# A change to a kernel

A Trainium2 kernel in Tile. Each change is traced through the code before it is run; then its result is given, and at the end why.

## The inputs

From the reference program:

~~~python
D_MODEL = 1024
BATCH = 1
SEQ = 512
DEPTH = 1
D_RNN = D_MODEL // 2
N_RNN_BLOCKS = 8
RNN_BLOCK = D_RNN // N_RNN_BLOCKS
CONV_WIDTH = 4
CONV_LEFT = 2
LRU_C = 8.0
N_ATTN_HEADS = 8
HEAD_DIM = 64
D_ATTN = N_ATTN_HEADS * HEAD_DIM
DILATED_PATTERNS = ((128, 1), (512, 4), (2048, 16))
Q_BLOCK = 128
N_BUCKETS = 32
MAX_DISTANCE = 1024
D_MIX = D_RNN + D_ATTN
D_IN = 2 * D_RNN + 3 * D_ATTN
D_FF = 4 * D_MODEL
EPS = 1e-6
NEG_INF = -1e30
kernel_name = "hybrid_rglru_dilated_attn_block"
_drawn_inputs = setup_inputs
def setup_inputs(seed: int = 0) -> dict:
    key = jax.random.key(seed)
    ks = jax.random.split(key, 24)
    f32 = jnp.float32
    def nrm(k, shape, s):
        return jax.random.normal(k, shape, f32) * s
    def gain(k, shape):
        return 1.0 + 0.02 * jax.random.normal(k, shape, f32)
    def lam(k):
        u = jax.random.uniform(k, (DEPTH, D_RNN), f32, minval=0.9, maxval=0.999)
        s = u ** (1.0 / LRU_C)
        return jnp.log(s) - jnp.log1p(-s)
    return {
        "x": jax.random.normal(ks[0], (BATCH, SEQ, D_MODEL), f32),
        "attn_norm_g": gain(ks[1], (DEPTH, D_MODEL)),
        "w_in": nrm(ks[2], (DEPTH, D_MODEL, D_IN), D_MODEL ** -0.5),
        "conv_w": nrm(ks[3], (DEPTH, CONV_WIDTH, D_RNN), CONV_WIDTH ** -0.5),
        "conv_b": nrm(ks[4], (DEPTH, D_RNN), 0.01),
        "lru_wa_fwd": nrm(ks[5], (DEPTH, N_RNN_BLOCKS, RNN_BLOCK, RNN_BLOCK), RNN_BLOCK ** -0.5),
        "lru_ba_fwd": nrm(ks[6], (DEPTH, D_RNN), 0.01),
        "lru_wx_fwd": nrm(ks[7], (DEPTH, N_RNN_BLOCKS, RNN_BLOCK, RNN_BLOCK), RNN_BLOCK ** -0.5),
        "lru_bx_fwd": nrm(ks[8], (DEPTH, D_RNN), 0.01),
        "lru_lam_fwd": lam(ks[9]),
        "lru_wa_bwd": nrm(ks[10], (DEPTH, N_RNN_BLOCKS, RNN_BLOCK, RNN_BLOCK), RNN_BLOCK ** -0.5),
        "lru_ba_bwd": nrm(ks[11], (DEPTH, D_RNN), 0.01),
        "lru_wx_bwd": nrm(ks[12], (DEPTH, N_RNN_BLOCKS, RNN_BLOCK, RNN_BLOCK), RNN_BLOCK ** -0.5),
        "lru_bx_bwd": nrm(ks[13], (DEPTH, D_RNN), 0.01),
        "lru_lam_bwd": lam(ks[14]),
        "rel_bias": nrm(ks[15], (N_BUCKETS, N_ATTN_HEADS), 0.5),
        "norm_rnn_g": gain(ks[16], (DEPTH, D_RNN)),
        "norm_attn_g": gain(ks[17], (DEPTH, D_ATTN)),
        "w_out": nrm(ks[18], (DEPTH, D_MIX, D_MODEL), D_MIX ** -0.5),
        "mlp_norm_g": gain(ks[19], (DEPTH, D_MODEL)),
        "w_up": nrm(ks[20], (DEPTH, D_MODEL, D_FF), D_MODEL ** -0.5),
        "w_down": nrm(ks[21], (DEPTH, D_FF, D_MODEL), D_FF ** -0.5),
        "final_norm_g": gain(ks[22], (D_MODEL,)),
    }
def setup_inputs(seed=0):
    import zlib
    import numpy as np
    out = dict(_drawn_inputs(seed))
    spreads = {}
    factors = {'lru_ba_fwd': 41.056,
     'lru_bx_fwd': 31.713,
     'lru_ba_bwd': 41.651,
     'lru_bx_bwd': 30.773,
     'norm_rnn_g': 74.933,
     'norm_attn_g': 79.315,
     'mlp_norm_g': 14.172,
     'final_norm_g': 22.615}
    for name, (base, spread) in spreads.items():
        noise = np.random.default_rng([zlib.crc32(name.encode()), seed]).standard_normal(out[name].shape)
        drawn = base * np.exp(spread * noise) if base else spread * noise
        out[name] = __import__('jax').numpy.asarray(drawn.astype(out[name].dtype))
    for name, factor in factors.items():
        out[name] = (out[name] * factor).astype(out[name].dtype)
    return out
~~~

## The kernel

This version passes the check below. Parts that the changes do not touch are left out, as marked.

~~~python
import math
from collections import deque
from contextlib import ExitStack
import numpy as np
import concourse.bass as bass
import concourse.tile as tile
from concourse import mybir
from concourse._compat import with_exitstack
from concourse.masks import make_identity
FT = mybir.dt.float32
FR = mybir.dt.float32r
AF = mybir.ActivationFunctionType
OP = mybir.AluOpType
P = 128
S = 512
D = 1024
KD = D // P
NH = 8
DH = 64
NBUCK = 32
MAXD = 1024
PATTERNS = ((128, 1), (512, 4), (2048, 16))
EPS = 1e-6
LRU_C = 8.0
NEG = -1e30
DFF = 4096
NF = DFF // P
PRE = 6
SC = (20, 21, 22, 23, 24, 25, 26, 27, 40, 41, 43, 45, 47, 49, 51, 53)
HF = NF // 2
NQ = HF // 4
TH = S // 2
NL = 3
AC = 128
VEC = {}
# ... lines 36 to 41 left out
NVEC = _o
NB3 = 3 * NBUCK + 1
STEPS = (
    "n0 n1 n2 4:11 4:t1 n3 4:t2 4:21 4:22 4:t3 8:11 8:t1 4:t4 8:t2 8:21 8:22 8:t3 12:11 12:t1 8:t4 12:t2 12:22 12:t3 12:21 12:t4",
    "0:11 0:t1 0:21 0:t2 0:22 0:t3 8:11 8:t1 0:t4 8:t2 8:21 8:22 8:t3 12:11 12:t1 8:t4 12:t2 12:21 12:22 12:t3 4:11 4:t1 12:t4 4:t2 4:22 4:t3 4:21 4:t4")
QUADS = ((4, 8, 12), (0, 8, 12, 4))
ON_ACT = {(h, f, k) for h in range(2) for f in QUADS[h] if (h, f) != (0, 4) for k in ("21", "22", "t3", "t4")}
OSEQ = ("11", "s2", "s3", "s4", "21", "s1", "22")
def up_steps(h):
    return [("n", int(s[1:])) if s[0] == "n" else (s.split(":")[1], int(s.split(":")[0])) for s in STEPS[h].split()]
def up_quadrants(w, f):
    a = w[f:f + 4].reshape(2, 2, P, 2, S).transpose(3, 0, 2, 1, 4)
    w[f:f + 4] = a.reshape(4, P, 2 * S).copy()
# ... lines 55 to 75 left out
def bias_rows(a):
    b, last = a[:NBUCK], a[NBUCK:]
    return np.concatenate([b, b, last, np.zeros((NBUCK - 1, a.shape[1]), np.float32), last], axis=0)
@with_exitstack
def hybrid_kernel(ctx: ExitStack, tc, xw0, xw, xn, w_in, w_v, w_out, w_up, w_dn, gates, vecs, rel, onehot, fg, out):
    nc = tc.nc
    consts = ctx.enter_context(tc.tile_pool(name="consts", bufs=1))
    big = ctx.enter_context(tc.tile_pool(name="big", bufs=1))
    stream = ctx.enter_context(tc.tile_pool(name="stream", bufs=3))
    work = ctx.enter_context(tc.tile_pool(name="work", bufs=1))
    dram = ctx.enter_context(tc.tile_pool(name="dram", bufs=1, space=bass.MemoryType.DRAM))
    psum = ctx.enter_context(tc.tile_pool(name="psum", bufs=1, space=bass.MemoryType.PSUM))
    ctx.enter_context(tc.manual_schedule(engines={nc.tensor.engine, nc.scalar.engine, nc.vector.engine, nc.gpsimd.engine}))
    act = nc.scalar.activation
    stt = nc.vector.scalar_tensor_tensor
    NG = 48
    def g_(name, dt=FT, shape=(P, S)):
        return work.tile(list(shape), dt, name=name, tag="g", bufs=NG)
    def small(name, w):
        return work.tile([P, w], FT, name=name, tag="sm%d" % w, bufs=8)
    def ps_(name, tag):
        return psum.tile([P, S], FT, name=name, tag=tag, bufs={"pj": 4, "gs": 2, "et": 2}[tag])
    def f(t):
        return t.bitcast(FT)
    vt = consts.tile([P, NVEC], FT, name="vt")
    def vec(n, i):
        return vt[:, VEC[n] + i:VEC[n] + i + 1]
    ones = consts.tile([P, P], FT, name="ones")
    nc.vector.memset(ones, 1.0)
    epsb = consts.tile([P, 1], FT, name="epsb")
    nc.vector.memset(epsb, EPS)
    ident = consts.tile([P, P], FT, name="ident")
    make_identity(nc, ident)
    mhalf = consts.tile([P, 4], FT, name="mhalf")
    nc.gpsimd.memset(mhalf, -0.5)
    warm = consts.tile([P, 1], FT, name="warm")
    act(warm, epsb, AF.Exp)
    pwarm = ps_("pwarm", "et")
    for _ in range(8):
        nc.tensor.matmul(pwarm[:, :P], lhsT=ones, rhs=ones, start=True, stop=True)
    def softplus_consts():
        ts, tt = nc.gpsimd.tensor_scalar, nc.gpsimd.tensor_tensor
        lam = vt[:, VEC["lam"]:VEC["lam"] + 8]
        e8, sp, z, z2, pl = [small(n, 8) for n in ("e8", "sp8", "z8", "z28", "pl8")]
        cneg = consts.tile([P, 8], FT, name="cneg")
        chalf = consts.tile([P, 8], FT, name="chalf")
        stt(e8, lam, -1.0, lam, op0=OP.mult, op1=OP.max)
        nc.vector.tensor_scalar(sp, lam, -1.0, 0.0, op0=OP.mult, op1=OP.max)
        yield
        act(e8, e8, AF.Exp, scale=-1.0)
        yield
        nc.vector.tensor_scalar(z, e8, 2.0, None, op0=OP.add)
        nc.vector.reciprocal(z, z)
        tt(z, z, e8, op=OP.mult)
        tt(z2, z, z, op=OP.mult)
        ts(pl, z2, 1.0 / 19, 1.0 / 17, op0=OP.mult, op1=OP.add)
        for c in (15, 13, 11, 9, 7, 5, 3, 1):
            if c == 7:
                yield
            tt(pl, pl, z2, op=OP.mult)
            ts(pl, pl, 1.0 / c, None, op0=OP.add)
        tt(pl, pl, z, op=OP.mult)
        ts(pl, pl, 2.0, None, op0=OP.mult)
        tt(sp, pl, sp, op=OP.add)
        ts(cneg, sp, -LRU_C, None, op0=OP.mult)
        ts(chalf, sp, 0.5 * LRU_C, None, op0=OP.mult)
        yield cneg, chalf
    spc = softplus_consts()
    chunks = []
    chunks.extend([None] * 3)
    chunks.append(w_in[3])
    for kp in range(4):
        chunks.append(w_v[kp])
    for ct in range(4, 8):
        chunks.append(w_in[ct])
    for p in range(4):
        chunks.append(w_in[12 + p])
        chunks.append(w_in[8 + p])
    for n in range(2):
        for q in range(2):
            chunks.append(w_out[0, n, q])
    for n in OSEQ:
        chunks.append(("o", n))
    cu, cq, cd_ = {}, {}, []
    for h in range(2):
        for kind, f0 in up_steps(h):
            if kind == "n":
                cu[h, f0] = len(chunks)
                chunks.append(w_up[h * HF + f0])
            else:
                cq[h, f0, kind] = len(chunks)
                chunks.append((h, kind, f0, "u"))
        cd_.append(len(chunks))
        for a, b in (("11", "s1"), ("s2", "22"), ("s3", "21")):
            for q in range(NQ):
                chunks.extend([(h, a, q), (h, b, q)])
        chunks.extend([(h, "s4", q) for q in range(NQ)])
    C_V, C_G, C_QK, C_WO, C_WA, C_UP = 4, 8, 12, 20, 24, 31
    raws, splits = {}, {}
    st = {"rc": 0}
    def ublock(h, b, f):
        return w_up[h * HF + f + {"11": 0, "12": 1, "21": 2, "22": 3}[b]]
    def source(c):
        if not isinstance(c, tuple):
            return c
        if c[0] == "o":
            return oblock(c[1])
        return ublock(*c[:3]) if len(c) == 4 else wblock(*c)
    def oblock(b):
        return w_out[1, int(b[1]) - 1, int(b[0]) - 1]
    def wblock(h, b, q):
        return w_dn[h, int(b[1]) - 1, (int(b[0]) - 1) * NQ + q]
    plain = deque(i for i, c in enumerate(chunks) if c is not None and not (isinstance(c, tuple) and c[1][0] in "st"))
    def emit_dma():
        if plain:
            i = plain.popleft()
            r = stream.tile([P, 1024], FT, name="wraw", tag="wraw", bufs=3)
            nc.sync.dma_start(r, source(chunks[i]))
            raws[i] = r
    held, swap = {}, {}
    ON_DVE = (7, 8, 9)
    for (h, f0, kind), i in cq.items():
        if kind == "11" and (h, f0) != (0, 4):
            swap[i], swap[i + 1] = i + 1, i
    def conv_hi(i):
        if i < len(chunks):
            i = swap.get(i, i)
            hi = stream.tile([P, 1024], FR, name="whi", tag="whi", bufs=4)
            if i in ON_DVE:
                nc.vector.tensor_copy(hi, raws[i])
            else:
                act(hi, raws[i], AF.Copy)
            splits[i] = (hi,)
    def conv_lo(i):
        if i < len(chunks):
            i = swap.get(i, i)
            r = raws.pop(i)
            lo = stream.tile([P, 1024], FR, name="wlo", tag="wlo", bufs=4)
            nc.vector.tensor_tensor(lo, r, f(splits[i][0]), op=OP.subtract)
            splits[i] += (lo,)
            c = chunks[i]
            if isinstance(c, tuple) and c[0] == "o":
                if c[1][0] != "s":
                    emit_dma()
            elif isinstance(c, tuple) and len(c) == 4:
                h, kind, f0 = c[:3]
                if kind == "t1" and cq[h, f0, "t2"] not in raws:
                    nc.gpsimd.dma_start(r, ublock(h, "22", f0), accum_op=OP.add)
                    raws[cq[h, f0, "t2"]] = r
                elif kind == "22":
                    t = raws[cq[h, f0, "t3"]]
                    nc.vector.tensor_tensor(t, t, r, op=OP.add)
                elif kind in ("t2", "21"):
                    held[kind] = r
                    if len(held) == 2:
                        t = held.pop("t2")
                        nc.vector.tensor_tensor(t, t, held.pop("21"), op=OP.add)
                        raws[cq[h, f0, "t4"]] = t
                        emit_dma()
                if kind in ("11", "22"):
                    emit_dma()
            elif isinstance(c, tuple) and c[1][0] == "s":
                nxt = {"s1": ("s2", "22"), "s2": ("s4", "21")}.get(c[1])
                if nxt:
                    nc.gpsimd.dma_start(r, wblock(c[0], nxt[1], c[2]), accum_op=OP.add)
                    raws[cd_[c[0]] + {"s2": 2 * NQ + 2 * c[2], "s4": 6 * NQ + c[2]}[nxt[0]]] = r
            else:
                emit_dma()
    def feed(c, k):
        if k == 2:
            conv_hi(c + 3)
        elif k == 4:
            conv_lo(c + 3)
    def feed_q(c, k):
        if k == 1:
            conv_hi(c + 3)
        elif k == 5:
            conv_lo(c + 3)
    def mm3(o, a, b, first, last, on=False):
        nc.tensor.matmul(o, lhsT=a[0], rhs=b[0], start=bool(first), stop=False, skip_group_check=on)
        nc.tensor.matmul(o, lhsT=a[0], rhs=b[1], start=False, stop=False, skip_group_check=on)
        nc.tensor.matmul(o, lhsT=a[1], rhs=b[0], start=False, stop=bool(last), skip_group_check=on)
    gwr = {}
    def gate_load(t):
        gwr[t] = g_("gwr", shape=(P, 4 * DH))
        nc.sync.dma_start(gwr[t], gates[t])
    h_hi = big.tile([P, KD, S], FR, name="h_hi", tag="bigA")
    h_lo = big.tile([P, KD, S], FR, name="h_lo", tag="bigB")
    XW, XG = S + 3 * P, S + KD
    xwt, w3 = [], []
    for k in range(KD):
        if 4 <= k < 7:
            xwt.append(stream.tile([P, 1024], FT, name="wraw", tag="wraw", bufs=3)[:, :XW])
        else:
            xwt.append(work.tile([P, 1024], FT, name="tw", tag="tw", bufs=4)[:, :XW if k else XG + 3 * P])
        if k == 0:
            nc.sync.dma_start(xwt[0][:, :XG], xw0[:, :XG])
            nc.sync.dma_start(xwt[0][:, XG:], xw0[:, XG:])
        else:
            nc.sync.dma_start(xwt[k], xw[k - 1])
        if k == 6:
            nc.sync.dma_start(vt, vecs)
    ag = consts.tile([P, KD], FT, name="ag")
    nc.gpsimd.tensor_copy(ag, xwt[0][:, S:XG])
    sqx = {}
    def cvx(k):
        x, w = xwt[k][:, :S], xwt[k][:, S if k else XG:]
        g = ag[:, k:k + 1] if k else xwt[0][:, S:S + 1]
        hi, lo = g_("w3h", FR), g_("w3l", FR)
        if k < 2:
            c = (2 * P, 3 * P)[k]
            act(h_hi[:, k, :c], x[:, :c], AF.Copy, scale=g)
            nc.vector.tensor_scalar(h_hi[:, k, c:], x[:, c:], g, None, op0=OP.mult)
            if k == 0:
                nc.vector.tensor_copy(hi[:, :2 * P], w[:, :2 * P])
                act(hi[:, 2 * P:3 * P], w[:, 2 * P:], AF.Copy)
            else:
                nc.vector.tensor_copy(hi[:, :3 * P], w)
        else:
            act(h_hi[:, k, :], x, AF.Copy, scale=g)
            act(hi[:, :3 * P], w, AF.Copy)
        stt(h_lo[:, k, :], x, g, f(h_hi)[:, k, :], op0=OP.mult, op1=OP.subtract)
        nc.vector.tensor_tensor(lo[:, :3 * P], w, f(hi)[:, :3 * P], op=OP.subtract)
        w3.append((hi, lo))
    def sq(k):
        sqx[k] = g_("sqx")
        act(sqx[k], xwt[k][:, :S], AF.Square)
    def addsq(k):
        nc.vector.tensor_tensor(sqx[0], sqx[0], sqx.pop(k), op=OP.add)
    cvx(0)
    sq(0)
    for k in range(1, KD):
        cvx(k)
        if 5 <= k < 7:
            next(spc)
        sq(k)
        if k >= 2:
            addsq(k - 1)
    emit_dma()
    for t in range(4):
        gate_load(t)
    emit_dma()
    addsq(7)
    emit_dma()
    def hk(k):
        return (h_hi[:, k, :], h_lo[:, k, :])
    def wk(c, k):
        if c < 3:
            return tuple(t[:, c * P:(c + 1) * P] for t in w3[k])
        hi, lo = splits[c]
        return (hi[:, k * P:(k + 1) * P], lo[:, k * P:(k + 1) * P])
    def fan(t, c, n, w):
        base = t[:, c:c + 1]
        return bass.AP(tensor=base.tensor, offset=base.offset, ap=[base.ap[0]] + ([[1, n]] if n > 1 else []) + [[0, w]])
    def rows_of(cols, tag):
        pr = ps_("prow", tag)
        for tt in range(4):
            nc.tensor.transpose(pr[:, tt * P:(tt + 1) * P], cols(tt), ident)
        return pr
    def rstd_cols(ssc, n):
        v = small("rv", 4)
        nc.vector.tensor_scalar(v, ssc, 1.0 / n, EPS, op0=OP.mult, op1=OP.add)
        r = consts.tile([P, 4], FT, name="rcol_%d" % st["rc"])
        st["rc"] += 1
        nc.gpsimd.tensor_tensor(r, v, mhalf, op=OP.pow)
        return r
    def row_tile(cols, tag):
        pr = rows_of(lambda tt: fan(cols, tt, 1, P), tag)
        r = g_("rrow")
        act(r, pr, AF.Copy)
        return r
    def col_sums(ss, tag):
        pc = ps_("pcs", tag)
        for tt in range(4):
            nc.tensor.matmul(pc[:, tt:tt + 1], lhsT=ss[:, tt * P:(tt + 1) * P], rhs=ones[:, 0:1], start=True, stop=True)
        return pc[:, 0:4]
    def turned(ss, tag):
        pc = ps_("pcs", tag)
        for tt in range(4):
            nc.tensor.transpose(pc[:, tt * P:(tt + 1) * P], ss[:, tt * P:(tt + 1) * P], ident)
        return pc
    def row_sums(pc):
        c = small("cs", 4)
        nc.vector.tensor_reduce(c, pc.rearrange("p (t c) -> p t c", t=4), axis=mybir.AxisListType.X, op=OP.add)
        return c
    pxr = {t: ps_("pxr", "pj") for t in range(3)}
    for k in range(KD):
        if k < 2:
# ... lines 364 to 371 left out
    relt = consts.tile([NB3, P], FT, name="relt")
    oht = [work.tile([NB3, S], FT, name="oht", tag="g", bufs=NG) for _ in range(2)]
    nbd = dram.tile([NH, 2 * S], FT, name="nbd")
    ohr = []
    relr = consts.tile([NB3, P], FR, name="relr")
    def bias_round(i):
        if i == 0:
            r = slice(NBUCK, 2 * NBUCK)
            nc.vector.tensor_copy(relr, relt)
            nc.vector.tensor_tensor(relr[r], relt[r], f(relr)[r], op=OP.subtract)
        t = work.tile([NB3, S], FR, name="ohr", tag="g", bufs=NG)
        ohr.append(t)
        r = slice(3 * NBUCK, NB3)
        nc.vector.tensor_copy(t, oht[i])
        nc.vector.tensor_tensor(t[r], oht[i][r], f(t)[r], op=OP.subtract)
    def bias_prep():
        for i in range(2):
            pbz = ps_("pbias", "pj")
            nc.tensor.matmul(pbz, lhsT=relr, rhs=ohr[i], start=True, stop=True)
            nbs = g_("nbs", shape=(NH, S))
            nc.vector.tensor_scalar(nbs, pbz[0:NH, :], -1.0, None, op0=OP.mult)
            nc.scalar.dma_start(nbd[:, i * S:(i + 1) * S], nbs)
    tws = {}
    def load_tw(h):
        t = work.tile([P, 1024], FT, name="tw", tag="tw", bufs=4)[:, :896]
        ap = bass.AP(tensor=nbd.tensor, offset=nbd.offset + h * 2 * S, ap=[[1, P], [1, 896]])
        nc.sync.dma_start(t, ap)
        tws[h] = t
# ... lines 400 to 402 left out
    def conv_a(t, pp):
        xr = g_("xr")
        nc.vector.tensor_tensor(xr, pp, rstd, op=OP.mult)
        c = g_("xc")
        act(c, xr, AF.Identity, scale=vec("w2", t), bias=vec("cb", t))
        xrt[t], xc[t] = xr, c
    def conv_b(t):
        xr, c = xrt.pop(t), xc[t]
        stt(c[:, 2:], xr[:, :S - 2], vec("w0", t), c[:, 2:], op0=OP.mult, op1=OP.add)
        stt(c[:, 1:], xr[:, :S - 1], vec("w1", t), c[:, 1:], op0=OP.mult, op1=OP.add)
        stt(c[:, :S - 1], xr[:, 1:], vec("w3", t), c[:, :S - 1], op0=OP.mult, op1=OP.add)
        xcs[t] = swapped("xcs", c)
    xcs = {}
    def swapped(name, t):
        o = g_(name)
        for b in range(2):
            nc.sync.dma_start(o[halves[1 - b]], t[halves[b]])
        return o
    def lru_gates(t):
        pg = [ps_("pg", "pj") for _ in range(4)]
        for j in range(2):
            for d in range(2):
                for b in range(2):
                    c = slice((2 * d + j) * DH, (2 * d + j + 1) * DH)
                    nc.tensor.matmul(pg[2 * d + j][halves[b ^ d]], lhsT=gwr[t][halves[b], c], rhs=xc[t][halves[b]], start=True, stop=True)
        for m in (0, 2, 1, 3):
            gact[t, m] = g_("ga")
            act(gact[t, m], pg[m], AF.Sigmoid, bias=vec(("ba0", "bx0", "ba1", "bx1")[m], t))
    def lru_x(t):
        for m, x in ((1, xc[t]), (3, xcs.pop(t))):
            o = gact[t, m]
            nc.vector.tensor_tensor(o, o, x, op=OP.mult)
        del gwr[t], xc[t]
    lru_a, lru_t = {}, {}
    def lru_exp(t):
        for d in range(2):
            r = gact[t, 2 * d]
            a = g_("la")
            act(a, r, AF.Exp, scale=cneg[:, d * 4 + t:d * 4 + t + 1])
            act(r, r, AF.Tanh, scale=chalf[:, d * 4 + t:d * 4 + t + 1])
            lru_a[t, d] = a
    def lru_sqrt(t):
        for d in range(2):
            act(gact[t, 2 * d], gact[t, 2 * d], AF.Sqrt)
    def lru_gelu(t):
        act(gt[t], gt[t], AF.Gelu_apprx_tanh)
# ... lines 449 to 451 left out
            def pre():
                r, ix, a = gact[t, 2 * d], gact.pop((t, 2 * d + 1)), lru_a[t, d]
                stt(r, a, 1.0, r, op0=OP.add, op1=OP.mult)
                nc.vector.tensor_tensor(ix, ix, r, op=OP.mult)
                hs.append(ix)
            def run():
                r, ix, a = gact.pop((t, 2 * d)), hs.pop(), lru_a.pop((t, d))
                if d == 0:
                    nc.vector.tensor_tensor_scan(r, a, ix, 0.0, op0=OP.mult, op1=OP.add)
                else:
                    nc.vector.tensor_tensor_scan(r[:, ::-1], a[:, ::-1], ix[:, ::-1], 0.0, op0=OP.mult, op1=OP.add)
                hs.append(r)
# ... lines 464 to 466 left out
        def pre1():
            keep = hs.pop()
            p1()
            hs.append(keep)
            hs[0], hs[1] = hs[1], hs[0]
        def keep_hs():
            r1()
            hs[1] = swapped("hs", hs[1])
            scanned[t] = hs
        return ops + [pre1, keep_hs]
    scanned = {}
    def scan_ops_end(t):
        def both():
            hs, g = scanned.pop(t), gt.pop(t)
            nc.vector.tensor_tensor(hs[0], hs[0], hs[1], op=OP.add)
            nc.vector.tensor_tensor(g, g, hs[0], op=OP.mult)
            yrnn[t] = g
        return both
# ... lines 485 to 487 left out
    def y_sq(y, half):
        t = g_("ysq")
        act(t, y, AF.Square)
        pend.setdefault(half, deque()).append(t)
    def y_add(half):
        q = pend[half].popleft()
        if half in ssy:
            nc.vector.tensor_tensor(ssy[half], ssy[half], q, op=OP.add)
        else:
            ssy[half] = q
    def y_hi(k, y):
        ycat[k] = (g_("yh", FR), g_("yl", FR))
        act(ycat[k][0], y, AF.Copy, scale=vec("yg", k))
    def y_lo(k, y):
        hi, lo = ycat[k]
        stt(lo, y, vec("yg", k), f(hi), op0=OP.mult, op1=OP.subtract)
    yrnn = {}
    rr = {}
    rc = {}
    def rnn_cols():
        rc[0] = rstd_cols(row_sums(turned(ssy[0], "et")), S)
    def proj_thunks(c, tag, done):
        o = {}
        def mk(k):
            def run():
                if k == 0:
                    o["p"] = ps_("pp", tag)
                mm3(o["p"], wk(c, k), hk(k), k == 0, k == KD - 1)
                feed(c, k)
                if k == KD - 1:
                    done(o["p"])
            return run
        return [mk(k) for k in range(KD)]
    def gate_evac(t, p):
        g = g_("gt")
        nc.vector.tensor_tensor(g, p, rstd, op=OP.mult)
        gt[t] = g
    def weave(main, sub, first, step):
        for n, th in enumerate(main):
            th()
            if sub and n >= first and (n - first) % step == 0:
                sub.popleft()()
    pxr[3] = ps_("pxr", "pj")
    def xmm(ks):
        for k in ks:
            mm3(pxr[3], wk(3, k), hk(k), k == 0, k == KD - 1)
# ... lines 534 to 544 left out
    cneg, chalf = next(spc)
    nc.gpsimd.dma_start(relt, rel)
    for i in range(2):
        nc.gpsimd.dma_start(oht[i], onehot[:, i * S:(i + 1) * S])
    xmm((3, 4))
    conv_b(0)
# ... lines 551 to 557 left out
    def lru_hooks(n):
        if n in (9, 10, 13, 14):
            lru_x({9: 0, 10: 1, 13: 2, 14: 3}[n])
        if n in (13, 14, 20, 21):
            lru_exp({13: 0, 14: 1, 20: 2, 21: 3}[n])
        if n in (17, 19, 28, 29):
            t = {17: 0, 19: 1, 28: 2, 29: 3}[n]
            lru_sqrt(t)
            scans.extend(scan_ops(t)[:4])
        if n in SC:
            scans.popleft()()
    GATES = {2: 0, 5: 1, 8: 2, 11: 3}
    pv = {}
    vtag = {0: "et", 2: "gs", 3: "gs", 1: "et"}
    steps = [(k, tt) for k in range(KD) for tt in (0, 2, 3, 1)]
    for n, (k, tt) in enumerate(steps):
        c = C_V + k // 2
        if k == 0:
            pv[tt] = ps_("pv", vtag[tt])
        hi, lo = splits[c]
        sl = slice((k % 2) * S, (k % 2 + 1) * S)
        tsl = slice(tt * P, (tt + 1) * P)
        mm3(pv[tt], (h_hi[:, k, tsl], h_lo[:, k, tsl]), (hi[:, sl], lo[:, sl]), k == 0, k == KD - 1)
        if n >= 16:
            feed(c, n % 8)
# ... lines 583 to 602 left out
    vs = big.tile([P, 4, S], FT, name="vs", tag="bigC")
    last = [scan_ops_end(t) for t in range(4)]
    def gate_done(t):
        def run(p):
            gate_evac(t, p)
        return run
    gsteps = [th for t in range(4) for th in proj_thunks(C_G + t, "pj", gate_done(t))]
    for n, th in enumerate(gsteps):
        th()
# ... lines 612 to 616 left out
    def q_evac(p, pp):
        t = raw[p, 0] = g_("qraw")
        stt(t[:, ::-1], pp, -(DH ** -0.5), rstd, op0=OP.mult, op1=OP.mult)
    def k_evac(p, pp):
        t = raw[p, 1] = g_("kraw")
        nc.vector.tensor_tensor(t, pp, rstd, op=OP.mult)
    def s_hi(p, is_k, e):
        t = sp[p, is_k, "h", e] = g_("kh" if is_k else "qs", FR)
        own, other = halves[e], halves[1 - e]
        act(t[own], raw[p, is_k][own], AF.Copy)
        if is_k:
            nc.sync.dma_start(f(t)[other], f(t)[own])
    def s_lo(p, is_k, e):
        hi = sp[p, is_k, "h", e]
        own, other = halves[e], halves[1 - e]
        if is_k:
            t = sp[p, 1, "l", e] = g_("kl", FR)
            nc.vector.tensor_tensor(t[own], raw[p, 1][own], f(hi)[own], op=OP.subtract)
            nc.sync.dma_start(f(t)[other], f(t)[own])
        else:
            nc.vector.tensor_tensor(hi[other], raw[p, 0][own], f(hi)[own], op=OP.subtract)
        if e == 1:
            del raw[p, is_k]
    et, en, zs = {}, {}, {}
    psq = {}
    def att_s(p, qt):
        c0 = P * qt
        psq[p] = [ps_("ps", "gs") for _ in range(2)]
        for e in range(2):
            q = sp[p, 0, "h", e][:, c0:c0 + P]
            nc.tensor.matmul(psq[p][e], lhsT=q, rhs=sp[p, 1, "h", e], start=True, stop=False)
            nc.tensor.matmul(psq[p][e], lhsT=q, rhs=sp[p, 1, "l", e], start=False, stop=True)
    def att_e(p, qt):
        if qt == 0:
            en[2 * p], en[2 * p + 1] = [], []
            zs[p] = small("zz", 8)
        pss = psq.pop(p)
        c0 = P * qt
        for e in range(2):
            h = 2 * p + e
            t = g_("e")
            mn = small("mn", 1)
            nc.vector.tensor_tensor_reduce(t, pss[e], tws[h][:, c0:c0 + S], 1.0, 3.0e38, OP.add, OP.min, mn)
            act(t, t, AF.Exp, scale=-1.0, bias=mn, accum_out=zs[p][:, 2 * qt + e:2 * qt + e + 1])
            en[h].append(t)
        if qt == 3:
            for e in range(2):
                del sp[p, 0, "h", e], sp[p, 1, "h", e], sp[p, 1, "l", e]
            del tws[2 * p], tws[2 * p + 1]
    def att_t(h, jt):
        pt = ps_("pt", "et")
        for qt in range(4):
            nc.tensor.transpose(pt[:, qt * P:(qt + 1) * P], en[h][qt][:, jt * P:(jt + 1) * P], ident)
        t = g_("ett")
        act(t, pt, AF.Copy)
        et[h, jt] = t
        if jt == 3:
            del en[h]
    pav, zrow = {}, {}
    z16 = {}
    def att_z(p):
        rz = small("rz", 8)
        nc.vector.reciprocal(rz, zs.pop(p))
        z16[p] = g_("z16")[:, :P]
        nc.vector.tensor_copy(z16[p], fan(rz, 0, 8, 16))
    def att_zt(p):
        pr = ps_("prow", "et")
        nc.tensor.transpose(pr[:, :P], z16[p], ident)
        act(z16[p], pr[:, :P], AF.Copy)
    def att_zd(p):
        zrow[p] = g_("zrow")
        t = z16.pop(p)
        for qt in range(4):
            r = t[32 * qt:32 * qt + 32]
            nc.sync.dma_start(zrow[p][:, qt * P:(qt + 1) * P],
                              bass.AP(tensor=r.tensor, offset=r.offset, ap=[r.ap[0], [0, 4], [1, P]]))
    def att_y(p):
        y_add(1)
    at, osum, osp, yat = {}, {}, {}, {}
    tl, tr = slice(0, TH), slice(TH, S)
    def o_tiles(n):
        if n not in osp:
            osp[n] = (g_("oh", FR), g_("ol", FR))
        return osp[n]
    def o_src(n, k):
        return at[k][:, tl] if n == "11" else osum[n, k]
    def o_hi(n, k):
        act(o_tiles(n)[0][:, k * TH:(k + 1) * TH], o_src(n, k), AF.Copy)
    def o_lo(n, k):
        hi, lo = osp[n]
        c = slice(k * TH, (k + 1) * TH)
        nc.vector.tensor_tensor(lo[:, c], o_src(n, k), f(hi)[:, c], op=OP.subtract)
    def o_hi2(k):
        act(o_tiles(k)[0], at[2 + k], AF.Copy)
    def o_lo2(k):
        nc.vector.tensor_tensor(osp[k][1], at[2 + k], f(osp[k][0]), op=OP.subtract)
    osb = {}
    def o_sum(n, k):
        if n not in osb:
            osb[n] = g_("osum")
        o = osum[n, k] = osb[n][:, k * TH:(k + 1) * TH]
        a = at[k]
        if n == "s1":
            nc.vector.tensor_tensor(o, at[k + 2][:, tr], a[:, tr], op=OP.subtract)
        elif n == "s2":
            stt(o, a[:, tl], -1.0, osum["s1", k], op0=OP.mult, op1=OP.subtract)
        elif n == "s3":
            nc.vector.tensor_tensor(o, a[:, tl], a[:, tr], op=OP.subtract)
        else:
            stt(o, osum["s2", k], -1.0, at[k + 2][:, tl], op0=OP.mult, op1=OP.subtract)
    def o_part(w, tt, k):
        if w in ("21", "s4"):
            c = slice((w == "s4") * TH + tt * P, (w == "s4") * TH + (tt + 1) * P)
            return [t[:, c] for t in osp[k]]
        return [t[:, k * TH + tt * P:k * TH + (tt + 1) * P] for t in osp[w]]
    def att_av(p, jts):
        if 0 in jts:
            pav[p] = ps_("pav", "gs" if p else "pj")
        for jt in jts:
            for e in range(2):
                a = slice(64 * e, 64 * e + 64)
                h = 2 * p + e
                nc.tensor.matmul(pav[p][a, :], lhsT=vs[:, jt, h * DH:(h + 1) * DH], rhs=et.pop((h, jt)),
                                 start=jt == 0, stop=jt == 3)
        if 3 in jts:
            y = g_("yp")
            nc.vector.tensor_tensor(y[:, ::-1], pav.pop(p), zrow.pop(p), op=OP.mult)
            yat[p] = y
            if p != 2:
                att_q(p)
                att_a(p)
    def att_q(p):
        y_sq(yat[p], 1)
    def att_a(p):
        at[p] = g_("at")
        act(at[p], yat[p], AF.Copy, scale=vec("yg", 4 + p))
    def q_thunks(p, is_k, tag="pj"):
        c = C_QK + 2 * p + 1 - is_k
        o = {}
        def mk(k):
            def run():
                if k == 0:
                    o["p"] = ps_("pqk", tag)
                mm3(o["p"], wk(c, k), hk(k), k == 0, k == KD - 1)
                feed_q(c, k)
                if k == KD - 1:
                    (k_evac if is_k else q_evac)(p, o["p"])
            return run
        return [mk(k) for k in range(KD)]
    x1, x1n = {}, {}
    def wo_thunks():
        order = [(0, tt, k) for tt in range(4) for k in range(4)] + [(1, tt, k) for h in (0, 2) for tt in range(4) for k in (h, h + 1)]
        pw = {}
        def mk(b, n, tt, k):
            def run():
                if k == 0:
                    pw[n, tt] = ps_("pwo", "pj")
                o = pw[n, tt]
                hi, lo = splits[C_WO + 2 * n + k // 2]
                sl, tsl = slice((k % 2) * S, (k % 2 + 1) * S), slice(tt * P, (tt + 1) * P)
                mm3(o, [t[:, tsl] for t in ycat[k]], (hi[:, sl], lo[:, sl]), k == 0, k == 3)
                if b in (1, 17, 21, 25):
                    conv_hi(C_WO + {1: 3, 17: 4, 21: 5, 25: 6}[b])
                if b in (3, 19, 23, 26):
                    conv_lo(C_WO + {3: 3, 19: 4, 23: 5, 26: 6}[b])
                if k == 3:
                    stt(x1[tt, n], o, rc[0][:, tt:tt + 1], x1[tt, n], op0=OP.mult, op1=OP.add)
            return run
        return [mk(b, *o) for b, o in enumerate(order)]
    KSPLIT = {7: s_hi, 8: s_lo}
    for n, th in enumerate(q_thunks(0, 1) + q_thunks(0, 0)):
        th()
        if n in KSPLIT:
            for e in range(2):
                KSPLIT[n](0, 1, e)
        if n % 4 == 0:
            lru_gelu(n // 4)
    fillers = deque()
    def fill(n):
        for _ in range(n):
            if fillers and fillers[0] is None:
                fillers.popleft()
                load_x()
            if fillers:
                fillers.popleft()()
    for p in range(1, 4):
        fillers.extend(q_thunks(p, 1) + q_thunks(p, 0))
    fillers.append(None)
    fillers.extend(wo_thunks())
    def load_x():
        xb = big.tile([P, KD, S], FT, name="x1", tag="bigA")
        for n in range(2):
            for g in range(4):
                x1[g, n] = xb[:, 2 * g + n, :]
                nc.sync.dma_start(x1[g, n], xn[2 * g + n])
        ws = big.tile([P, 4, 1024], FT, name="ws", tag="bigB")
        for i, (n, bs) in enumerate((("s2", ("11", "12", "22")), ("s3", ("12", "22")), ("s4", ("11", "12", "22", "21")), ("s1", ("11", "12")))):
            t = raws[C_WA + OSEQ.index(n)] = ws[:, i, :]
            nc.sync.dma_start(t, oblock(bs[0]))
            for b in bs[1:]:
                nc.gpsimd.dma_start(t, oblock(b), accum_op=OP.add)
    def rnn_end(t):
        last[t]()
    def rnn_sq(t):
        y_sq(yrnn[t], 0)
    def hi(t):
        return lambda: y_hi(t, yrnn[t])
    def lo(t):
        return lambda: y_lo(t, yrnn.pop(t))
    def end(t):
        return lambda: rnn_end(t)
    def sq_(t):
        return lambda: rnn_sq(t)
    def add():
        y_add(0)
    def op(fn, *a):
        return lambda: fn(*a)
    plan = {(0, 0, 0): [end(0)], (0, 0, 2): [sq_(0), add], (0, 0, 3): [end(1)],
            (0, 1, 1): [sq_(1)],
            (0, 2, 3): [add],
            (1, 0, 2): [end(2)],
            (1, 1, 0): [sq_(2)], (1, 1, 2): [end(3)], (1, 1, 4): [add],
            (1, 3, 0): [sq_(3)], (1, 3, 2): [hi(0)], (1, 3, 3): [add, hi(1)], (2, 0, 2): [rnn_cols],
            (2, 0, 0): [lo(0), lo(1)], (2, 0, 4): [hi(2)],
            (2, 1, 2): [hi(3)], (2, 1, 4): [lo(2)], (2, 2, 3): [lo(3)]}
    for i in range(3):
        for key, (is_k, fn, e) in {(0, 2): (1, s_hi, 0), (0, 3): (1, s_hi, 1), (1, 0): (1, s_lo, 0), (1, 1): (1, s_lo, 1),
                                   (2, 2): (0, s_hi, 0), (2, 3): (0, s_hi, 1), (3, 0): (0, s_lo, 0), (3, 1): (0, s_lo, 1)}.items():
            plan.setdefault((i,) + key, []).append(lambda fn=fn, a=(i + 1, is_k, e): fn(*a))
    def beside(*key):
        for e in plan.pop(key, ()):
            e()
    for n in range(PRE):
        if n == 0:
            for fn in (s_hi, s_lo):
                for e in range(2):
                    fn(0, 0, e)
        fill(1)
    assert not scans
    for key, fs in (((4, 1, 2), [(att_a, 2), (o_sum, "s1", 0), (o_sum, "s2", 0), (o_sum, "s3", 0), (o_sum, "s3", 1), (o_sum, "22", 0)]),
                    ((4, 2, 0), [(o_hi, "s2", 0), (o_hi, "11", 0)]), ((4, 2, 2), [(o_lo, "s2", 0), (o_lo, "11", 0)]),
                    ((4, 3, 0), [(att_q, 2), (o_hi, "11", 1), (o_hi, "s3", 0), (o_hi, "s3", 1)]), ((4, 3, 2), [(o_lo, "11", 1), (o_lo, "s3", 0)]),
                    ((4, 3, 4), [(att_y, 2), (o_lo, "s3", 1), (o_hi2, 0), (o_hi, "s1", 0), (o_hi, "22", 0)])):
        plan[key] = [op(*a) for a in fs]
    FILL = {(4, 0): (0, 1, 0, 0), (4, 1): (0, 1, 0, 1), (4, 2): (0, 1, 0, 0), (4, 3): (0, 1, 0, 0)}
    AVS = {2: (0,), 4: (1, 2)}
    for i in range(5):
        for u in range(4):
            if i < 4:
                att_s(i, u)
                if u == 0 and i < 3:
                    load_tw(2 * i + 2)
                if u == 2 and i < 3:
                    load_tw(2 * i + 3)
            if i >= 1:
                att_t(2 * i - 2, u)
                att_t(2 * i - 1, u)
            if i < 4:
                att_e(i, u)
            if u == 0 and i >= 1:
                att_z(i - 1)
            if u == 0:
                for p in AVS.get(i, ()):
                    att_av(p, range(4))
            beside(i, u, 0)
            fill(FILL.get((i, u), (1, 1, 1, 1))[0])
            beside(i, u, 1)
            fill(FILL.get((i, u), (1, 1, 1, 1))[1])
            if u == 1 and i >= 1:
                att_zd(i - 1)
            if u == 0:
                for p in AVS.get(i, ()):
                    if p != 2:
                        att_y(p)
            beside(i, u, 2)
            fill(FILL.get((i, u), (1, 1, 1, 1))[2])
            beside(i, u, 3)
            if u == 0 and i >= 1:
                att_zt(i - 1)
            fill(FILL.get((i, u), (1, 1, 1, 1))[3])
            beside(i, u, 4)
    assert not plan
    def load_t(half, n, f0):
        t = work.tile([P, 1024], FT, name="tw", tag="tw", bufs=4)
        nc.sync.dma_start(t, ublock(half, "12", f0))
        for b in {"t1": ("11",), "t2": ("11", "22"), "t3": ()}[n]:
            nc.gpsimd.dma_start(t, ublock(half, b, f0), accum_op=OP.add)
        raws[cq[half, f0, n]] = t
    hb, hm, po = {}, {}, {}
    OEND = {"11": (0, 0), "21": (0, 0), "s1": (1, 1), "22": (0, 1), "s2": (0, 1), "s3": (1, 1), "s4": (1, 0)}
    def wo_m(w, tt, k):
        b, tag = {"21": ("c", "pj"), "s1": ("b", "et"), "22": ("b", "et")}.get(w, ("a", "pj"))
        new = w in ("11", "21", "s1")
        if new and tt == 0 and k == 0:
            po[b] = [ps_("pwo", tag) for _ in range(2)]
        hi, lo = splits[C_WA + OSEQ.index(w)]
        sl = slice(k * S, (k + 1) * S)
        mm3(po[b][tt], o_part(w, tt, k), (hi[:, sl], lo[:, sl]), k == 0 and new, k == 1, True)
    def wo_x(w, tt):
        b = {"21": "c", "s1": "b", "22": "b"}.get(w, "a")
        i, n = OEND[w]
        g = 2 * i + tt
        if w in ("s4", "21", "s1", "22"):
            x1n[g, n] = g_("x1n")
        stt(x1n.get((g, n), x1[g, n]), po[b][tt], (nrc if n else rc[1])[:, g:g + 1], x1[g, n], op0=OP.mult, op1=OP.add)
    def h2_t(k, tag):
        if not hb:
            hb["h"] = big.tile([P, KD, S], FR, name="h2h", tag="bigB")
            hb["l"] = big.tile([P, KD, S], FR, name="h2l", tag="bigC")
        pt = ps_("pxt", tag)
        n, j = k // 4, k % 4
        for tt in range(4):
            nc.tensor.transpose(pt[:, tt * P:(tt + 1) * P], x1n[tt, n][:, j * P:(j + 1) * P], ident)
        act(hb["h"][:, k, :], pt, AF.Copy, scale=vec("mg", k))
        hm[k] = g_("hm")
        act(hm[k], pt, AF.Copy, scale=vec("mg", k))
    def h2_l(k):
        nc.vector.tensor_tensor(hb["l"][:, k, :], hm[k], f(hb["h"])[:, k, :], op=OP.subtract)
    fill(1)
    att_av(3, range(4))
    att_y(3)
    o_lo2(0)
    fill(3)
    cs = col_sums(ssy[1], "gs")
    rc[1] = rstd_cols(cs, S)
    o_sum("s1", 1)
    o_sum("s2", 1)
    o_hi("s2", 1)
    fill(len(fillers))
    nrc = consts.tile([P, 4], FT, name="nrc")
    nc.vector.tensor_scalar(nrc, rc[1], -1.0, None, op0=OP.mult)
    def cv(j):
        return {0: lambda: conv_hi(C_WA + j), 3: lambda: conv_lo(C_WA + j)}
    BES = {w: cv(i + 3) for i, w in enumerate(OSEQ)}
    BES["11"].update({1: lambda: (o_lo("s2", 1), o_hi2(1))})
    BES["11"].update({2: lambda: o_lo("s1", 0)})
    BES["21"].update({2: lambda: o_lo("22", 0)})
    BES["s2"].update({1: lambda: o_lo2(1), 2: lambda: o_hi("s1", 1)})
    BES["s3"].update({1: lambda: (o_lo("s1", 1), o_sum("22", 1)), 2: lambda: o_hi("22", 1)})
    BES["s4"].update({1: lambda: o_lo("22", 1)})
    BES["s1"].update({1: lambda: h2_t(0, "pj"), 2: lambda: h2_t(1, "pj"), 3: lambda: (conv_lo(C_WA + 8), h2_l(0))})
    BES["22"].update({1: lambda: (h2_t(2, "pj"), h2_l(1)), 2: lambda: (h2_t(3, "pj"), conv_lo(C_WA + 9)), 3: lambda: (h2_l(2), h2_l(3))})
    for w in OSEQ:
        for i in range(4):
            tt, k = i // 2, i % 2
            wo_m(w, tt, k)
            if k == 1:
                wo_x(w, tt)
            if i in BES[w]:
                BES[w][i]()
        if w in ("s3", "s4", "21"):
# ... lines 968 to 971 left out
    def x1_sq(tt, n):
        s = small("ssn", 1)
        scr = g_("scr")
        act(scr, x1n[tt, n], AF.Square, accum_out=s)
        ssn[tt, n] = s
        if n == 1:
            r = consts.tile([P, 1], FT, name="r2_%d" % tt)
            nc.vector.tensor_tensor(r, ssn[tt, 0], s, op=OP.add)
            nc.vector.tensor_scalar(r, r, 1.0 / D, EPS, op0=OP.mult, op1=OP.add)
            nc.vector.reciprocal(r, r)
            r2[tt] = r
    rb, opa, opsplit, opdone = {}, {}, {}, set()
    def h2k(k):
        return (h2h[:, k, :], h2l[:, k, :])
    def up_pair(q):
        p = q % (HF // 4)
        if q < HF // 4 or not all((x, t) in rb_done for x in (p, q) for t in range(2)):
            if q >= HF // 4 or not all((p + HF // 4, t) in rb_done for t in range(2)):
                return
            q = p + HF // 4
# ... lines 992 to 995 left out
        def end():
            stt(s4, s2, -1.0, a12, op0=OP.mult, op1=OP.subtract)
            opdone.add(p)
        opq.append(lambda: nc.vector.tensor_tensor(e, a22, a21, op=OP.subtract))
        opq.append(lambda: stt(s2, a11, -1.0, e, op0=OP.mult, op1=OP.subtract))
        opq.append(lambda: nc.vector.tensor_tensor(s3, a11, a21, op=OP.subtract))
        opq.append(end)
    opq = deque()
    def op_next():
        if opq:
            opq.popleft()()
    rb_done = set()
    def up_evac(ff, p):
        q, c = ff // 2, slice((ff % 2) * TH, (ff % 2 + 1) * TH)
        for t in range(2):
            if (q, t) not in rb:
                rb[q, t] = g_("a")
            act(rb[q, t][:, c], p[:, t * TH:(t + 1) * TH], AF.Relu)
        if ff % 2:
            for t in range(2):
                nc.vector.tensor_tensor(rb[q, t], rb[q, t], rb[q, t], op=OP.mult)
                rb_done.add((q, t))
            up_pair(q)
    SUMS = ("t1", "t2", "t3", "22")
    hsd = [dram.tile([P, 1024], FT, name="hsd%d" % i) for i in range(4)]
    hsum, hsp = {}, {}
    left, right = slice(0, TH), slice(TH, S)
    def h_sums(k):
# ... lines 1024 to 1028 left out
        e, s2, s3, s4 = [hsum[n, m][:, c] for n in SUMS]
        nc.vector.tensor_tensor(e, b[:, right], a[:, right], op=OP.subtract)
        stt(s2, a[:, left], -1.0, e, op0=OP.mult, op1=OP.subtract)
        nc.vector.tensor_tensor(s3, a[:, left], a[:, right], op=OP.subtract)
        stt(s4, b[:, left], -1.0, s2, op0=OP.mult, op1=OP.subtract)
        if k % 2:
            for i, n in enumerate(SUMS):
                nc.sync.dma_start(hsd[i][:, m * S:(m + 1) * S], hsum[n, m])
    HSEQ = [(n, m) for n in ("t1", "t2", "22", "t3") for m in range(2)]
    HJ = 20
    def h_load(i):
        n, m = HSEQ[i]
        if i == 6:
            st["hs"] = big.tile([P, 2, S], FT, name="hs", tag="bigA")
        hsum[n, m] = st["hs"][:, i - 6, :] if i >= 6 else g_("hs")
        nc.sync.dma_start(hsum[n, m], hsd[SUMS.index(n)][:, m * S:(m + 1) * S])
    def h_hi(n, m):
        hsp[n, m] = (g_("hh", FR), g_("hl", FR))
        act(hsp[n, m][0], hsum[n, m], AF.Copy)
    def h_lo(n, m):
        nc.vector.tensor_tensor(hsp[n, m][1], hsum.pop((n, m)), f(hsp[n, m][0]), op=OP.subtract)
    def h_part(kind, k):
        if kind in SUMS:
            c = slice((k % 2) * TH, (k % 2 + 1) * TH)
            return [x[:, c] for x in hsp[kind, k // 2]]
        k, c = {"11": (k, left), "21": (k + 4, left), "t4": (k + 4, right)}[kind]
        return [x[:, k, c] for x in (h2h, h2l)]
# ... lines 1056 to 1089 left out
    def a_parts(w, q):
        return {"11": lambda: rb[q, 0], "21": lambda: rb[q + HF // 4, 0], "s4": lambda: rb[q + HF // 4, 1]}.get(w, lambda: opa[w, q])()
    def a_hi(w, q):
        if w == "s1":
            t = work.tile([P, 1024], FR, name="tw", tag="tw", bufs=4)
            hi, lo = t[:, :S], t[:, S:]
        else:
            hi, lo = g_("ah", FR), g_("al", FR)
        act(hi, a_parts(w, q), AF.Copy)
        opsplit[w, q] = (hi, lo)
    def a_lo(w, q):
        hi, lo = opsplit[w, q]
        nc.vector.tensor_tensor(lo, a_parts(w, q), f(hi), op=OP.subtract)
        if w in ("s1", "s2", "s3", "22"):
            del opa[w, q]
        elif w == "11":
            del rb[q, 0]
        elif w == "21":
            del rb[q + HF // 4, 0]
        else:
            del rb[q + HF // 4, 1]
    sso, xf = {}, {}
    def fin_half(tt, n):
        s = small("sso", 1)
        scr = g_("scr")
        act(scr, x1n[tt, n], AF.Square, accum_out=s)
        sso[tt, n] = s
    rfs = {}
    def fin_r(tt):
        r = rfs[tt] = small("rf", 1)
        nc.vector.tensor_tensor(r, sso[tt, 0], sso[tt, 1], op=OP.add)
        act(r, r, AF.Sqrt, scale=1.0 / D, bias=epsb)
    def fin(tt):
        r = rfs.pop(tt)
        nc.vector.reciprocal(r, r)
        o = g_("ot")
        act(o, xf[tt], AF.Copy, scale=r)
        nc.sync.dma_start(out[tt * P:(tt + 1) * P, S:], o)
        o = g_("ot")
        stt(o, x1n[tt, 0], r, fgt[0], op0=OP.mult, op1=OP.mult)
        nc.sync.dma_start(out[tt * P:(tt + 1) * P, 0:S], o)
    def fin_left(tt, p):
        x, sa, b = x1n[tt, 0], small("sso", 1), small("rf", 1)
        xf[tt, 0] = g_("xf")
        stt(x[:, left], p[:, left], r2[tt], x[:, left], op0=OP.mult, op1=OP.add)
        act(g_("scr")[:, left], x[:, left], AF.Square, accum_out=sa)
        stt(x[:, right], p[:, right], r2[tt], x[:, right], op0=OP.mult, op1=OP.add)
        nc.vector.tensor_tensor(xf[tt, 0][:, left], x[:, left], fgt[0][:, left], op=OP.mult)
        act(b, sa, AF.Identity, scale=1.0 / D, bias=sso[tt, 1])
        return b
# ... lines 1140 to 1154 left out
    def fin_other(tt):
        fin_half(tt, 1)
        if tt == 3:
            act(sso[3, 1], sso[3, 1], AF.Identity, scale=1.0 / D, bias=epsb)
        xf[tt] = g_("xf")
        nc.vector.tensor_tensor(xf[tt], x1n[tt, 1], fgt[1], op=OP.mult)
    def load_s1(half, ts, qs=range(NQ)):
        for q in qs:
            t = ts[:, q, :]
            nc.sync.dma_start(t, wblock(half, "11", q))
            nc.gpsimd.dma_start(t, wblock(half, "12", q), accum_op=OP.add)
            raws[cd_[half] + 2 * q + 1] = t
    def load_s3(half, q):
        t = work.tile([P, 1024], FT, name="tw", tag="tw", bufs=4)
        nc.sync.dma_start(t, wblock(half, "12", q))
        nc.gpsimd.dma_start(t, wblock(half, "22", q), accum_op=OP.add)
        raws[cd_[half] + 4 * NQ + 2 * q] = t
    ts = None
    nr2 = {}
    for half in range(2):
# ... lines 1175 to 1180 left out
        if half == 0:
            start = 3
            pu = [ps_("pu", "pj") for _ in range(start)]
            for k in range(KD):
                if k == 1:
                    for j in range(4, 8):
                        h2_t(j, "gs" if j < 6 else "et")
                        h2_l(j)
                for i in range(start):
# ... lines 1190 to 1206 left out
        def scale_neg():
            nonlocal ts
            ts = big.tile([P, NQ, 1024], FT, name="ts", tag="bigA")
            for tt in range(4):
                nr2[tt] = consts.tile([P, 1], FT, name="nr2_%d" % tt)
                nc.vector.tensor_scalar(nr2[tt], r2[tt], -1.0, None, op0=OP.mult)
        def next_a():
            if todo and todo[0][1] in ready:
                a_hi(*todo[0])
                a_lo(*todo.popleft())
        def up_tile(ff, late=()):
            p = ps_("pu", "pj")
            c = cu[half, ff]
            for k in range(KD):
# ... lines 1221 to 1230 left out
        def up_step(kind, f0, late):
            bank, keep = banks.setdefault(f0, {}), keeps.setdefault(f0, {})
            x = {"t1": "c", "22": "c", "21": "b"}.get(kind, "a")
            if x not in bank:
                bank[x] = ps_("pu", {"a": "pj" if (half, f0) == (1, 0) else "gs", "b": "pj", "c": "et"}[x])
            c = cq[half, f0, kind]
            hi, lo = splits[c]
            for n in range(8):
                e, k = n // 4, n % 4
                sl = slice(n * P, (n + 1) * P)
                mm3(bank[x][:, e * TH:(e + 1) * TH], (hi[:, sl], lo[:, sl]), h_part(kind, k),
                    n == 0 and kind in ("11", "t1", "21"), n == 7, True)
                feed(c, n)
# ... lines 1244 to 1252 left out
        def split_h(n, m):
            def run():
                h_hi(n, m)
                h_lo(n, m)
            return run
        def xt(tt, n):
            return lambda: x1_sq(tt, n)
        def load_1(q):
            def run():
                nonlocal ts
                if half == 1 and q == 0:
                    ts = big.tile([P, NQ, 1024], FT, name="ts", tag="bigA")
                load_s1(half, ts, (q,))
            return run
# ... lines 1267 to 1293 left out
        def add(src, i, tt, n):
            g = 2 * i + tt
            stt(x1n[g, n], src, (nr2 if n == 1 else r2)[g], x1n[g, n], op0=OP.mult, op1=OP.add)
# ... lines 1297 to 1311 left out
        def dmm(j, dst, tt, k2, c=slice(0, S), new=False):
            _, w, q = seq[j]
            hi, lo = splits[cd + j]
            sl = slice(k2 * S + c.start, k2 * S + c.stop)
            ah, al = opsplit[w, q]
            tsl = slice(k2 * TH + tt * P, k2 * TH + (tt + 1) * P)
            mm3(dst[tt][:, c], (ah[:, tsl], al[:, tsl]), (hi[:, sl], lo[:, sl]), new or q == 0 and k2 == 0 and w in ("11", "s1", "21"), q == NQ - 1 and k2 == 1, True)
        def dfeed(j, m):
            if m == 0:
                conv_hi(cd + j + 3)
            elif m == 1:
                conv_lo(cd + j + 3)
            elif m == 2 and todo:
                a_hi(*todo[0])
            elif m == 3 and todo:
                a_lo(*todo.popleft())
        dtag = {"11": "gs", "s1": "et", "21": "pj"}
        dst = {}
        assert len(todo) <= 25
        for j in range(7 * NQ):
            _, w, q = seq[j]
            if q == 0:
                if w in dtag:
                    dst[w] = [ps_("pd", dtag[w]) for _ in range(2)]
                else:
                    dst[w] = dst["s1" if w == "22" else "11"]
# ... lines 1338 to 1363 left out
        if half == 1:
# ... lines 1365 to 1389 left out
            for j, k2 in ks[-NL:]:
                dmm(j, dst["s4"], 1, k2, left)
            pr = ps_("pd", "pj")
            for j, k2 in ks[-NL:]:
                dmm(j, [None, pr], 1, k2, right, (j, k2) == ks[-NL])
            bl = fin_left(3, dst["s4"][1])
            fin_right(3, pr, bl)
def kernel(**inputs):
# ... lines 1398 to 1402 left out
    def cols(v):
        return v.reshape(-1, P).T
# ... lines 1405 to 1421 left out
    def other(v):
        return v.reshape(4, 2, DH)[:, ::-1].reshape(-1)
# ... lines 1424 to 1437 left out
    for n, arr in arrs.items():
        feed["in_%s_dram" % n] = arr
        args.append(nc.dram_tensor("in_%s_dram" % n, arr.shape, mybir.dt.from_np(arr.dtype),
                                   kind="ExternalInput").ap())
    args.append(nc.dram_tensor("out_0_dram", (S, D), FT, kind="ExternalOutput").ap())
# ... lines 1443 to 1447 left out
~~~

## The check

Each version is built for the chip and then run in the instruction-level simulator with its race detector on. The run must end, and the outputs must be finite and agree with the reference within bounds. A version can fail by a data race, a semaphore race, a deadlock, NaN or inf, wrong values, a read of memory that it has not written, or a refusal by the build. The simulator fills memory that was never written with NaN and refuses most reads of bytes that still belong to an earlier tile. Tile gives a tile its slot at its first write; tiles of one tag take their slots in the order in which the code first writes them, while other ready work may be reordered; a deadlock over slots is found when the kernel is built.

## Change 1, to the kernel above

~~~diff
--- before.py
+++ after.py
@@ -731,7 +731,7 @@
         return [t[:, k * TH + tt * P:k * TH + (tt + 1) * P] for t in osp[w]]
     def att_av(p, jts):
         if 0 in jts:
-            pav[p] = ps_("pav", "gs" if p else "pj")
+            pav[p] = ps_("pav", "gs" if p not in (0,) else "pj")
         for jt in jts:
             for e in range(2):
                 a = slice(64 * e, 64 * e + 64)
@@ -859,7 +859,7 @@
                     ((4, 3, 4), [(att_y, 2), (o_lo, "s3", 1), (o_hi2, 0), (o_hi, "s1", 0), (o_hi, "22", 0)])):
         plan[key] = [op(*a) for a in fs]
     FILL = {(4, 0): (0, 1, 0, 0), (4, 1): (0, 1, 0, 1), (4, 2): (0, 1, 0, 0), (4, 3): (0, 1, 0, 0)}
-    AVS = {2: (0,), 4: (1, 2)}
+    AVS = {4: (0, 1, 2)}
     for i in range(5):
         for u in range(4):
             if i < 4:
~~~

### Trace

1. Diff.
   - Hunk 1: `"gs" if p not in (0,) else "pj"` replaces `"gs" if p else "pj"`; it touches the PSUM tag of `pav`.
   - Hunk 2: `AVS` goes from `{2: (0,), 4: (1, 2)}` to `{4: (0, 1, 2)}`. `att_av(0, range(4))` and `att_y(0)` move from round i=2, u=0 to round i=4, u=0. This touches the `et` and `zrow` tiles (tag "g", 48 slots), `yp`, `ysq`, `at[0]`, and one "pj" bank.

2. Hunk 1. `p` takes 0, 1, 2, 3. The tags are "pj", "gs", "gs", "gs" in both forms, so the line is equivalent.

3. Do the moved values still arrive before their readers? `at[0]` is written by `att_a(0)` inside `att_av(0)` at (4,0). Its first reader is `(o_sum, "s1", 0)` at (4,1,2). `att_q(0)` and `att_q(1)` push two entries into `pend[1]` before `att_y(0)` and `att_y(1)` pop them. `et.pop((h, jt))` for heads 0 and 1 finds entries made in round 1, and `zrow[0]` exists from (1,1). Names and order hold.

4. Does lifetime hold? Each `g_("ett")` lasts until the `att_av` matmul that reads it. Heads 0 and 1 fill 8 slots in round 1. Formerly round 2's start released them; now they stay through rounds 2 and 3. `zrow[0]` also stays. Against that, `at[0]` and the `ysq` kept as `ssy[1]` no longer exist in those rounds. The net is 8 + 1 - 2 = 7 more slots.

5. How far have the fillers come? There are 48 Q/K thunks, then `None`, then 32 `wo_thunks`. `PRE` runs 6, and rounds 0 to 3 run 16 each: 22, 38, 54, 70. The Q/K thunks end at the second fill of (2,2). By the end of round 3, 22 `wo` thunks have run. `order` reads `ycat[0]` and `ycat[1]` up to index 23, and `ycat[2]` and `ycat[3]` up to index 31. All 8 `yh`/`yl` tiles, complete after `lo(3)` at (2,2,3), therefore stay live through round 3.

6. Live "g" tiles entering round 3:
   - `ett` of heads 0 to 3: 16
   - `e` of pair 2: 8
   - `qs`, `kh`, `kl` of pair 3, two each, read until `att_s(3, 3)`: 6
   - `ycat`: 8
   - `zrow[0]`, `zrow[1]`: 2

   The sum is 40 of 48.

7. Round 3 by hand.
   - u=0: `att_t(4,0)`, `att_t(5,0)` give 42; `att_e(3,0)` gives 44; `att_z(2)` adds `z16`, 45.
   - u=1: two `ett` give 47; `att_e(3,1)` with e=0 takes 48; with e=1 it asks for a 49th.

   `att_zd(2)` stands after this in the code and replaces `z16` by `zrow[2]`, another "g" tile, so it gains nothing. Even with `z16` ignored, u=2 would raise the demand to 22 `ett` + 14 `e` + 6 + 8 + 3 `zrow` = 53. The former code gives 53 - 7 = 46 there, which fits.

8. Can another engine free a slot while the vector engine stands at that `e`? Tensor, scalar, vector and gpsimd are under `manual_schedule`, so they keep code order.
   - The `ett` of heads 0 to 3 are released only in round 4, on TensorE.
   - Pair 2's `e` are released only by `att_t(.., 3)`, at u=3.
   - Pair 3's q and k need `att_s(3, 3)`.
   - `ycat` needs late `wo` thunks.

   TensorE reaches `att_s(3, 2)`, which needs both "gs" banks. One still holds `pss[1]` of qt=1, unread by the blocked `tensor_tensor_reduce`. TensorE thus waits for the vector engine, and the vector engine waits for a slot that TensorE must release. That is a closed cycle.

9. Could it close already in round 2? At (2,2), after `att_e`: 14 `ett`, 14 `e`, 6 for pair 2, 4 `kh`/`kl` for pair 3, 7 of `ycat`, `yrnn[3]`, 2 `zrow` make 48, plus `rstd` if it is a "g" row. Its assignment is in left-out lines, so this place stays open; round 3 does not depend on it.

10. PSUM: `pav[0]` in "pj" at (4,0) would be drained by the `yp` multiply, alongside the `pwo` tiles in four banks. That point is never reached.

11. Weighing: values and names are consistent, and no race appears because slots are guarded. The certain fault is the demand for more than 48 "g" slots in round 3, with every release behind the blocked write. The forecast is a slot deadlock found when the kernel is built.

Verdict before the run: it deadlocks (chance of passing: 4 in 100).

### Result

The version deadlocked.

~~~text
DeadlockException: Deadlock detected!
Tile wraw_1804 (needed by I-1805, InstDMACopy from kernel.py::193) is waiting for a slot of tag 'wraw' (without tag= or offset=, a tile's tag is its name) of pool 'stream' (bufs=3); all of that tag's slots are held by wraw_1367, wraw_1502, wraw_1616.
Tile e_1700 (needed by I-1702, InstCustomDveAnt from kernel.py::659) is waiting for a slot of tag 'g' of pool 'work' (bufs=48); all of that tag's slots are held by e_1392, e_1396, e_1466, e_1470, e_1527, e_1531, e_1598, e_1602, e_1647, e_1651, e_1696, ett_1153, ett_1160, ett_1214, ett_1221, ett_1276, ett_1283, ett_1325, ett_1332, ett_1382, ett_1389, ett_1457, ett_1464, ett_1518, ett_1525, ett_1589, ett_1596, ett_1637, ett_1644, ett_1687, ett_1694, kh_1425, kh_1432, kl_1474, kl_1480, qs_1543, qs_1571, yh_1352, yh_1359, yh_1443, yh_1491, yl_1353, yl_1360, yl_1444, yl_1492, z16_1657, zrow_1245, z [cut]
Tile ps_1724 (needed by I-1727, InstMatmult from kernel.py::647) is waiting for a slot of tag 'gs' of pool 'psum' (bufs=2); all of that tag's slots are held by ps_1677, ps_1723.
Tile tw_2159 (needed by I-2160, InstDMACopy from kernel.py::901) is waiting for a slot of tag 'tw' (without tag= or offset=, a tile's tag is its name) of pool 'work' (bufs=4); all of that tag's slots are held by tw_1375, tw_1511, tw_2104, tw_2130.
Tile ts_2881 (needed by I-2953, InstDMACopy from kernel.py::1164) is waiting for a slot of tag 'bigA' of pool 'big' (bufs=1); all of that tag's slots are held by x1_1545.
If the tiles on a line above must be live at the same time, raise bufs= for their tag or give some of them another tag.
  line 1443, in kernel: with _tile.TileContext(nc) as tc:
~~~

## Trying a fix

Step 7 found it, and step 8 the cycle: `e_1700` is the 49th "g" tile of 48 at (3,1). Tile `ps_1724` waits for a "gs" bank held by `ps_1677` and `ps_1723`. Pair 0's `ett` must be freed before that write, still later than round 2.

~~~diff
--- before.py
+++ after.py
@@ -860,5 +860,5 @@
         plan[key] = [op(*a) for a in fs]
     FILL = {(4, 0): (0, 1, 0, 0), (4, 1): (0, 1, 0, 1), (4, 2): (0, 1, 0, 0), (4, 3): (0, 1, 0, 0)}
-    AVS = {4: (0, 1, 2)}
+    AVS = {3: (0,), 4: (1, 2)}
     for i in range(5):
         for u in range(4):
~~~

Round 2 stays as in the failing build, which got past it. At (3,0) 45 "g" slots are live, `yp` makes 46, then eight `ett` and `zrow[0]` go; with `at[0]` and `ysq` 38 remain, and u=2 needs 46 as in the former code. `pav[0]` now shares "pj" with one open `pwo` bank of four. The remaining risk is the thin margin at (3,0), which looks small. Chance of passing: 94 in 100.

The patched version passed the check.

The pass confirms that the build gets past round 3 and the outputs agree; the patched version was not run on a chip. The patch cures the fault for the check, without adding order beyond the change. It gives up half of the delay: pair 0 moves by one round, not two. At (3,0) `yp` does not make 46: the `att_av` matmuls, the last readers of pair 0's `ett`, run before the multiply that writes `yp`, so those eight slots can be free by then. Nor is (3,0) the tightest place: round 3 reaches 46 at u=2, and step 9 counts 48 at (2,2), which the patch leaves as it was.

## Why change 1 failed

The rule, from the message and the code, is that a tile whose tag has no free slot waits until a holder has had its last use, and that engines under `manual_schedule` keep code order. Before the change, `AVS = {2: (0,), 4: (1, 2)}` placed the last reads of pair 0's `ett` ahead of round 3, so their slots were free when its writes asked for them.

On a chip. The build stops while the instructions are being ordered, so no program exists and nothing reaches a chip.

The trace in hindsight. Steps 7 and 8 decided it, and both hold. Step 9 left open whether round 2 already blocks, because the assignment of `rstd` is left out. The result settles that: the tile refused is the one from round 3. The patched version agrees, since its code for round 2 is that of the failing version and it passed.

Step 8's account of which bank is unread fits the message, though the message does not say which stage `ps_1677` belongs to.

To carry over. When a consumer is moved to a later round, count the slots of the tag its inputs share at every stage in between, and check whether the instructions that free them stand, in engine order, behind the write that needs one.
